# A change to a kernel

A Trainium2 kernel in Tile. Each change is traced through the code before it is run; then its result is given, and at the end why.

## The inputs

From the reference program:

~~~python
D_MODEL = 1024
BATCH = 1
SEQ = 512
DEPTH = 2
N_MIXERS = 2
S5_GROUP = 16
S5_GROUPS = D_MODEL // S5_GROUP
S5_STATE = 64
N_HEADS = 16
HEAD_DIM = D_MODEL // N_HEADS
IDX_HEADS = 8
IDX_DIM = 64
TOPK_MAX = 256
Q_BLOCK = 128
ROPE_THETA = 10000.0
D_FF = ((8 * D_MODEL // 3 + 255) // 256) * 256
N_S5 = (DEPTH + 1) // 2
N_DSA = DEPTH // 2
DSA_PROJ = 3 * D_MODEL + IDX_HEADS * IDX_DIM + IDX_DIM + IDX_HEADS
EPS = 1e-6
kernel_name = 'hybrid_s5_dsa_swiglu_trunk'
_drawn_inputs = setup_inputs
def setup_inputs(seed: int = 0) -> dict:
    key = jax.random.key(seed)
    ks = jax.random.split(key, 20)
    f32 = jnp.float32
    nrm = lambda k, shape, s: jax.random.normal(k, shape, f32) * s
    x = jax.random.normal(ks[0], (BATCH, SEQ, D_MODEL), f32)
    n_idx = jnp.arange(S5_STATE, dtype=f32)
    s5_lambda_re = -0.5 + nrm(ks[1], (N_S5, S5_GROUPS, S5_STATE), 0.01)
    s5_lambda_im = math.pi * n_idx[None, None, :] + nrm(ks[2], (N_S5, S5_GROUPS, S5_STATE), 0.01)
    s5_log_dt = jax.random.uniform(ks[3], (N_S5, S5_GROUPS), f32, math.log(1e-3), math.log(1e-1))
    s5_b_re = nrm(ks[4], (N_S5, S5_GROUPS, S5_STATE, S5_GROUP), (2 * S5_GROUP) ** -0.5)
    s5_b_im = nrm(ks[5], (N_S5, S5_GROUPS, S5_STATE, S5_GROUP), (2 * S5_GROUP) ** -0.5)
    s5_c_re = nrm(ks[6], (N_S5, S5_GROUPS, S5_GROUP, S5_STATE), (2 * S5_STATE) ** -0.5)
    s5_c_im = nrm(ks[7], (N_S5, S5_GROUPS, S5_GROUP, S5_STATE), (2 * S5_STATE) ** -0.5)
    s5_d = nrm(ks[8], (N_S5, D_MODEL), 1.0)
    s5_w_glu = nrm(ks[9], (N_S5, D_MODEL, 2 * D_MODEL), D_MODEL ** -0.5)
    dsa_w_in = nrm(ks[10], (N_DSA, D_MODEL, DSA_PROJ), D_MODEL ** -0.5)
    dsa_q_norm = 1.0 + nrm(ks[11], (N_DSA, HEAD_DIM), 0.02)
    dsa_k_norm = 1.0 + nrm(ks[12], (N_DSA, HEAD_DIM), 0.02)
    dsa_w_o = nrm(ks[13], (N_DSA, D_MODEL, D_MODEL), D_MODEL ** -0.5)
    ffn_w_gate_up = nrm(ks[14], (DEPTH, D_MODEL, 2 * D_FF), D_MODEL ** -0.5)
    ffn_w_down = nrm(ks[15], (DEPTH, D_FF, D_MODEL), D_FF ** -0.5)
    norm_mix = 1.0 + nrm(ks[16], (DEPTH, D_MODEL), 0.02)
    norm_ffn = 1.0 + nrm(ks[17], (DEPTH, D_MODEL), 0.02)
    return {'x': x, 's5_lambda_re': s5_lambda_re, 's5_lambda_im': s5_lambda_im, 's5_log_dt': s5_log_dt,
            's5_b_re': s5_b_re, 's5_b_im': s5_b_im, 's5_c_re': s5_c_re, 's5_c_im': s5_c_im,
            's5_d': s5_d, 's5_w_glu': s5_w_glu, 'dsa_w_in': dsa_w_in, 'dsa_q_norm': dsa_q_norm,
            'dsa_k_norm': dsa_k_norm, 'dsa_w_o': dsa_w_o, 'ffn_w_gate_up': ffn_w_gate_up,
            'ffn_w_down': ffn_w_down, 'norm_mix': norm_mix, 'norm_ffn': norm_ffn}
def setup_inputs(seed=0):
    import zlib
    import numpy as np
    out = dict(_drawn_inputs(seed))
    spreads = {}
    factors = {'s5_lambda_re': 8.0, 'dsa_q_norm': 8.0, 'dsa_k_norm': 8.0, 'norm_mix': 2.902}
    for name, (base, spread) in spreads.items():
        noise = np.random.default_rng([zlib.crc32(name.encode()), seed]).standard_normal(out[name].shape)
        drawn = base * np.exp(spread * noise) if base else spread * noise
        out[name] = jnp.asarray(drawn.astype(out[name].dtype))
    for name, factor in factors.items():
        out[name] = (out[name] * factor).astype(out[name].dtype)
    return out
~~~

## The kernel

This version passes the check below. Parts that the changes do not touch are left out, as marked.

~~~python
from contextlib import ExitStack
from functools import partial
import numpy as np
import concourse.bass as bass
import concourse.tile as tile
from concourse import mybir
from concourse.masks import make_identity
from concourse._compat import with_exitstack
F32 = mybir.dt.float32
F32R = mybir.dt.float32r
BF16 = mybir.dt.bfloat16
I32 = mybir.dt.int32
# ... lines 13 to 15 left out
PSUM = bass.MemoryType.PSUM
P = 128
D = 1024
S = 512
KT = D // P
FF = 2816
FT = FF // P
EPS = 1e-6
TB = S // P
G = 64
H16 = 16
SP = 64
GP = G // 2
T8 = 8
# ... lines 30 to 36 stand in the diff
LN2_LO = -2.12194440e-4
EXPC = (1.9875691500e-4, 1.3981999507e-3, 8.3334519073e-3, 4.1665795894e-2, 1.6666665459e-1, 5.0000001201e-1)
TWO_PI = 0.6366197723675814
PIO2 = (1.5703125, 4.837512969970703125e-4, 7.549789948768648e-8)
SINC = (-1.9515295891e-4, 8.3321608736e-3, -1.6666654611e-1)
COSC = (2.443315711809948e-5, -1.388731625493765e-3, 4.166664568298827e-2)
NH = 16
HD = 64
IH = 8
TOPK = 128
FILL = -1.0e30
GONE = -3.0e38
NEG = 2.0**100
AHEAD = 2
NA = 15
NB = 4
def rope_consts():
    inv = (10000.0 ** (-np.arange(0, HD, 2) / HD)).astype(np.float32)
    ang = np.arange(S, dtype=np.float32)[:, None] * inv[None, :]
# ... lines 56 to 61 stand in the diff
    def new(self, dt=F32):
        self.n += 1
        return self.pool.tile(self.shape, dt, name=f"{self.tag}{self.n}")
    def tt(self, a, b, op, out=None):
        out = self.new() if out is None else out
        self.eng.tensor_tensor(out, a, b, op=op)
        return out
    def mul(self, a, b, out=None):
        return self.tt(a, b, ALU.mult, out)
    def add(self, a, b, out=None):
        return self.tt(a, b, ALU.add, out)
    def sub(self, a, b, out=None):
        return self.tt(a, b, ALU.subtract, out)
    def ts(self, a, s1, s2, op0, op1=None, out=None):
        out = self.new() if out is None else out
        if op1 is None:
            self.eng.tensor_scalar(out, a, s1, None, op0=op0)
        else:
            self.eng.tensor_scalar(out, a, s1, s2, op0=op0, op1=op1)
        return out
    def stt(self, a, s, b, op0, op1, out=None):
# ... lines 83 to 128 stand in the diff
        self.mul(ar, br, t1)
        self.mul(ai, bi, t2)
        self.mul(ar, bi, t3)
        self.mul(ai, br, t4)
        return self.sub(t1, t2, outr), self.add(t3, t4, outi)
class Trunk:
    def __init__(self, tc, ctx):
        self.tc, self.nc = tc, tc.nc
        nc = tc.nc
        self.cp = ctx.enter_context(tc.tile_pool(name="const", bufs=1))
        self.xp = ctx.enter_context(tc.tile_pool(name="xp", bufs=1))
        self.hp = ctx.enter_context(tc.tile_pool(name="hp", bufs=1))
        self.wp = ctx.enter_context(tc.tile_pool(name="wp", bufs=3))
        self.ap = ctx.enter_context(tc.tile_pool(name="ap", bufs=1))
        self.tp = ctx.enter_context(tc.tile_pool(name="tp", bufs=2))
        self.pp = ctx.enter_context(tc.tile_pool(name="pp", bufs=4, space=PSUM))
        self.ident = self.cp.tile([P, P], F32, name="ident")
        make_identity(nc, self.ident)
        self.ones = self.cp.tile([P, P], F32, name="ones")
        nc.vector.memset(self.ones, 1.0)
        self.mean = self.cp.tile([P, 1], F32, name="mean")
        nc.vector.memset(self.mean, 1.0 / D)
        self.mhalf = self.cp.tile([P, 8], F32, name="mhalf")
        nc.vector.memset(self.mhalf, -0.5)
        self.x = None
        self.turn = 0
    def slot(self, tag, shape, name, dt=F32):
        return self.ap.tile(shape, dt, name=name, tag=tag)
    def scratch(self, k, shape, name, dt=F32):
        return self.xp.tile(shape, dt, name=name, tag=f"x{k}")
    def hslot(self, k, shape, name, dt=F32):
        return self.hp.tile(shape, dt, name=name, tag=f"h{k}")
    def tmp(self, tag, name=None):
        bufs = dict(A=2, B=2, ssq=1)[tag]
        return self.tp.tile([P, S], F32, name=name or tag, tag=tag, bufs=bufs)
    def acc(self, which=None):
        if which is None:
            self.turn = 1 - self.turn
            which = self.turn
        return self.pp.tile([P, S], F32, name=f"acc{which}", bufs=2)
    def tr(self):
        return self.pp.tile([P, S], F32, name="tr", bufs=2)
    def lg(self):
        return self.pp.tile([P, S], F32, name="lg", bufs=2)
    def wblock(self, src, nk, cols, lo_engine=None):
        nc = self.nc
        raw_t = self.wp.tile([P, KT * P], F32, name="w_raw", bufs=2)
        hi_t = self.wp.tile([P, KT * P], F32R, name="w_hi", bufs=3)
        lo_t = self.wp.tile([P, KT * P], F32R, name="w_lo", bufs=3)
        raw, hi, lo = (t[:, : nk * cols] for t in (raw_t, hi_t, lo_t))
        v = "p (k c) -> p k c"
        nc.sync.dma_start(out=raw.rearrange(v, k=nk), in_=src)
        nc.scalar.activation(hi, raw, AF.Copy)
        if lo_engine is None:
            nc.vector.tensor_tensor(lo, raw, hi, op=ALU.subtract)
        else:
            lo_engine.tensor_tensor(lo, raw, hi, op=ALU.subtract)
        return hi.rearrange(v, k=nk), lo.rearrange(v, k=nk)
    def mm3(self, out, whi, wlo, xx, start, stop):
        mm = self.nc.tensor.matmul
        mm(out, lhsT=whi, rhs=xx[:, 0], start=start, stop=False)
        mm(out, lhsT=whi, rhs=xx[:, 1], start=False, stop=False)
        mm(out, lhsT=wlo, rhs=xx[:, 0], start=False, stop=stop)
    def norm_split(self, gain):
# ... lines 193 to 195 left out
        for k in range(KT):
# ... lines 197 to 202 left out
            else:
                sq = self.tmp("A", "sq")
# ... lines 205 to 215 left out
    def rinv_bcast(self, rt):
# ... lines 217 to 220 left out
        pb = self.tr()
        nc.tensor.matmul(pb, lhsT=self.ones, rhs=diag, start=True, stop=True)
# ... lines 223 to 225 left out
    def ffn(self, gain, w_gu, w_dn, after=None):
# ... lines 227 to 232 left out
        for f in range(NA):
            a.append(("a", f))
        for f in range(NA, FT):
            a.append(("b", (f - NA) // 2, (f - NA) % 2))
        at, big = [], {}
        for f in range(FT):
            ps = []
            for off in (0, FF):
                whi, wlo = self.wblock(gu[:, :, off + f * P : off + (f + 1) * P], KT, P)
                pt = self.acc()
                for k in range(KT):
                    self.mm3(pt, whi[:, k], wlo[:, k], h[k], k == 0, k == KT - 1)
                ps.append(pt)
            g = self.tmp("A", "g")
            nc.vector.tensor_tensor(g, ps[0], rinv, op=ALU.mult)
            nc.scalar.activation(g, g, AF.Silu)
            u = self.tmp("B", "u")
            nc.vector.tensor_tensor(u, ps[1], rinv, op=ALU.mult)
            nc.vector.tensor_tensor(u, u, g, op=ALU.mult)
            if a[f][0] == "a":
                t = self.slot(f"a{f}", [P, 2, S], f"f{f}", F32R)
            else:
                _, i, j = a[f]
                if i not in big:
                    big[i] = self.slot(f"b{i}", [P, 2, 2, S], f"fb{i}", F32R)
                t = big[i][:, j]
            nc.scalar.activation(t[:, 0], u, AF.Copy)
            nc.vector.tensor_tensor(t[:, 1], u, t[:, 0], op=ALU.subtract)
            at.append(t)
        for d in range(KT):
            pt = self.acc()
            f0 = 0
            for n in (8, 7, 7):
                whi, wlo = self.wblock(dn[:, f0 : f0 + n, d * P : (d + 1) * P], n, P)
                for j in range(n):
                    f = f0 + j
                    self.mm3(pt, whi[:, j], wlo[:, j], at[f], f == 0, f == FT - 1)
                f0 += n
            if after is not None and d > 0:
                after(d - 1)
            nc.vector.tensor_tensor(self.x[d], pt, self.x[d], op=ALU.add)
# ... lines 274 to 286 stand in the diff
        hB = self.hslot(4, [P, 2, GP, H16], "hB")
        hC = self.hslot(5, [P, 2, GP, H16], "hC")
        Br, Bd, Bs = hB[:, 0], hB[:, 1], hC[:, 0]
        pst = [hC[:, 1].rearrange("p g h -> p (g h)").rearrange("p (k g) -> p k g", k=T8),
               self.tmp("ssq", "psti").rearrange("p (k g) -> p k g", k=T8)]
        Cst = self.hslot(6, [P, G, H16], "Cst")
        Csw = sp.tile([P, G, H16], F32, name="Csw")
        Dd = self.hslot(7, [P, D], "Dd")
        pwr = sp.tile([P, 9, GP], F32, name="pwr")
        pwi = sp.tile([P, 9, GP], F32, name="pwi")
        qr = sp.tile([P, T8, GP], F32, name="qr")
        qi = sp.tile([P, T8, GP], F32, name="qi")
        qs = sp.tile([P, T8, GP], F32, name="qs")
        ephr = sp.tile([P, 6, GP], F32, name="ephr")
        ephi = sp.tile([P, 6, 2, GP], F32, name="ephi")
        r8 = sp.tile([P, GP], F32, name="r8")
        lam = sp.tile([GP, 2, P], F32, name="lam")
        nc.sync.dma_start(out=lam[:, 0], in_=lre.rearrange("(gp g2) p -> gp (g2 p)", g2=2))
# ... lines 305 to 446 stand in the diff
            def tb(t):
                return t[:, gs].unsqueeze(2).to_broadcast(sh4)
            W = self.slot(f"a{8 + u % 2}", [P, 2, UGP, T8, H16], "W")
            k1 = self.scratch(0, sh4, "k1")
            k2 = self.scratch(1, sh4, "k2")
            V.tensor_tensor(k1, tb(Br), pw(qs), op=ALU.mult)
            V.tensor_tensor(k2, tb(Bs), pw(qi), op=ALU.mult)
# ... lines 454 to 483 stand in the diff
                n = 1 << i
                sh = [P, 2, UGP, n]
                e1t = sp.tile([P, 2, UGP, NCH // 2], F32, name="e1")
                e2t = sp.tile([P, 2, UGP, NCH // 2], F32, name="e2")
                e1, e2 = e1t[:, :, :, :n], e2t[:, :, :, :n]
                mr = ephr[:, i, gs].unsqueeze(1).unsqueeze(3).to_broadcast(sh)
                mi = ephi[:, i, :, gs].unsqueeze(3).to_broadcast(sh)
# ... lines 491 to 510 stand in the diff
            Eb = E[:, 0:1].to_broadcast(sh)
# ... lines 512 to 523 stand in the diff
            V.tensor_tensor(z2, z[:, ::-1], ES[:, ::-1], op=ALU.mult)
            for i in range(2):
                for g2 in range(2):
                    hs = slice(g2 * SP, (g2 + 1) * SP)
# ... lines 528 to 537 stand in the diff
                def tb(t):
# ... lines 539 to 556 stand in the diff
            yk = self.slot(f"a{u}", [P, 2, S], f"y{u}", F32R)
            pv = pt.rearrange("p (i c) -> p i c", c=NCH)
            hi = yk[:, 0].rearrange("p (c i) -> p i c", i=T8)
            lo = yk[:, 1].rearrange("p (c i) -> p i c", i=T8)
            AC.activation(hi, pv, AF.Copy)
# ... lines 562 to 593 stand in the diff
            r = self.slot(f"a{8 + t}", [P, D], f"xr{t}")
            nc.sync.dma_start(out=r, in_=xt[:, t])
            xr.append(r)
        self.x = []
        for k in range(KT):
            xk = self.xp.tile([P, S], F32, name=f"xk{k}", tag=f"x{k}")
            px = self.tr()
            for t in range(TB):
                PE.transpose(px[:, t * P : (t + 1) * P], xr[t][:, k * P : (k + 1) * P], ident)
            AC.activation(xk, px, AF.Copy)
            self.x.append(xk)
        for d in range(KT):
            ps = []
            for i in (1, 0):
                ps.append(glu_sum(d, i, cut[d, i], KT))
            sg = self.tmp("A", "sg")
            vl = self.tmp("B", "vl")
            V.tensor_tensor(sg, ps[0], part[d // 2][:, d % 2, 1], op=ALU.add)
            AC.activation(sg, sg, AF.Sigmoid)
            V.tensor_tensor(vl, ps[1], part[d // 2][:, d % 2, 0], op=ALU.add)
            V.tensor_tensor(vl, vl, sg, op=ALU.mult)
            V.tensor_tensor(self.x[d], self.x[d], vl, op=ALU.add)
        st.close()
    def rope(self, out, src, tab, t, nh, a, b):
        nc = self.nc
        H = HD // 2
        cosb = tab[:, t, 0:HD].unsqueeze(1).to_broadcast([P, nh, HD])
        nc.vector.tensor_tensor(a, src, cosb, op=ALU.mult)
        half = "p n (s d) -> p n s d"
        sinb = tab[:, t, HD : 2 * HD].rearrange("p (s d) -> p s d", s=2).unsqueeze(1).to_broadcast([P, nh, 2, H])
        nc.vector.tensor_tensor(b.rearrange(half, s=2), src.rearrange(half, s=2)[:, :, ::-1], sinb, op=ALU.mult)
        nc.vector.tensor_tensor(out, a, b, op=ALU.add)
    def dsa(self, gain, w_in, qg, kg, w_o, rope_ap):
        nc, tc = self.nc, self.tc
        V, PL, AC, PE = nc.vector, nc.gpsimd, nc.scalar, nc.tensor
        win = w_in.rearrange("(k p) f -> p k f", p=P)
        wo = w_o.rearrange("(k p) d -> p k d", p=P)
        st = ExitStack()
        sp = st.enter_context(tc.tile_pool(name="dsas", bufs=1, side="right", reuse_waits="tile"))
        h, rt = self.norm_split(gain)
        rtab = self.slot("b3", [P, 3, TB, 2 * HD], "rtab")
        nc.sync.dma_start(out=rtab[:, 0], in_=rope_ap.rearrange("(t p) c -> p t c", p=P))
        H = HD // 2
        for i, g in ((1, qg), (2, kg)):
            gbt = sp.tile([P, HD], F32, name=f"rope_g{i}")
            nc.sync.dma_start(out=gbt, in_=g.rearrange("(o d) -> o d", o=1).to_broadcast([P, HD]))
# ... lines 640 to 647 left out
        PL.affine_select(out=masks[0], in_=masks[0], compare_op=ALU.is_ge, fill=-NEG, base=0,
                         pattern=[[-1, P]], channel_multiplier=1)
        r2 = sp.tile([P, TB], F32, name="r2")
        V.tensor_tensor(r2, rt, rt, op=ALU.mult)
# ... lines 652 to 659 left out
        qi = [[big[:, 2 * e : 2 * e + 2] for e in range(2)]
              for big in (self.slot(f"b{i}", [P, 4, S], f"qi{i}", F32R) for i in range(2))]
        ki = self.slot("a12", [P, 2, S], "ki", F32R)
        def weights(c0, n):
            nk = min(KT, KT * P // n)
            out = []
            for k0 in range(0, KT, nk):
                m = min(nk, KT - k0)
                whi, wlo = self.wblock(win[:, k0 : k0 + m, c0 : c0 + n], m, n, PL)
                out += [(whi[:, j], wlo[:, j]) for j in range(m)]
            return out
        def project(w, t, n):
            pt = self.acc(proj_bank[0])
            ts = slice(t * P, (t + 1) * P)
# ... lines 674 to 709 left out
        def put_q(dst, ro, t, odd=1):
# ... lines 711 to 808 left out
        def outputs(s):
            if s == 2:
                return [self.slot(t, [P, 2, S], f"o{t}", F32R) for t in ("a10", "a11")]
            ob = self.slot({0: "b0", 1: "b1", 3: "b3"}[s], [P, 2, 2, S], f"ob{s}", F32R)
            return [ob[:, 0], ob[:, 1]]
        steps = [(s, b, i) for s in range(4) for b in range(TB) for i in range(4)]
# ... lines 815 to 829 left out
            sm = sp.tile([P, 1], F32, name="sm", bufs=4)
# ... lines 831 to 899 left out
        with tc.manual_schedule(engines={mybir.EngineType.PE}):
# ... lines 901 to 916 left out
        pt = self.tr()
# ... lines 918 to 947 left out
def kernel(**inputs):
# ... lines 949 to 957 left out
    for name, a in named.items():
        arrays[f"in_{name}_dram"] = a
        args.append(nc.dram_tensor(f"in_{name}_dram", a.shape, _mybir.dt.from_np(a.dtype), kind="ExternalInput").ap())
    for i, (shape, dtype) in enumerate(_OUTS):
        dt = _mybir.dt.from_np(_np.dtype(dtype))
        args.append(nc.dram_tensor(f"out_{i}_dram", shape, dt, kind="ExternalOutput").ap())
# ... lines 964 to 967 left out
~~~

## The check

Each version is built for the chip and then run in the instruction-level simulator with its race detector on. The run must end, and the outputs must be finite and agree with the reference within bounds. A version can fail by a data race, a semaphore race, a deadlock, NaN or inf, wrong values, a read of memory that it has not written, or a refusal by the build. The simulator fills memory that was never written with NaN and refuses most reads of bytes that still belong to an earlier tile. Tile gives a tile its slot at its first write; tiles of one tag take their slots in the order in which the code first writes them, while other ready work may be reordered; a deadlock over slots is found when the kernel is built. The race detector takes semaphore waits and drains, with what follows from them, as order. Queue order serves between TensorE's matmuls and transposes, except in the row-tile case below; on another engine it does not order a compute instruction's write after an earlier compute instruction's read, whatever the distance. It also counts as data races, when nothing orders them, two engines on one PSUM bank and 32-partition quadrant, reads included; two matmuls from different row tiles of one tiling mode into one bank and quadrant; and two Pool instructions in which different Q7 cores both read or both write the same 16 partitions, the cores being counted from each operand's start partition. A wait on an engine's compute instruction covers its earlier compute instructions. Most reads of SBUF or PSUM bytes last written under another tensor's name are refused, padding included.

## Change 1, to the kernel above

~~~diff
--- before.py
+++ after.py
@@ -30,7 +30,10 @@
 NCH = S // T8
 UN = 8
 UGP = GP // UN
-GLU_BLOCKS = (0, 0, 4, 4, 2, 2, 2, 2)
+GLU_BLOCKS = (0, 3, 3, 3, 2, 2, 2, 1)
+PIECES = ((0, 0), (1, 0), (2, 2), (4, 2), (3, 2), (4, 3), (5, 3), (4, 3))
+VADD = False
+GLO = False
 ROUND = 12582912.0
 LOG2E = 1.4426950408889634
 LN2_HI = 0.693359375
@@ -56,6 +59,16 @@
     cos = np.cos(ang).astype(np.float32)
     sin = np.sin(ang).astype(np.float32)
     return np.concatenate([cos, cos, -sin, sin], axis=1)
+def braid(*steps):
+    out, live = [None] * len(steps), list(enumerate(steps))
+    while live:
+        for it in list(live):
+            try:
+                next(it[1])
+            except StopIteration as e:
+                out[it[0]] = e.value
+                live.remove(it)
+    return out
 class Small:
     def __init__(self, eng, pool, shape, tag):
         self.eng, self.pool, self.shape, self.tag, self.n = eng, pool, list(shape), tag, 0
@@ -83,46 +96,82 @@
         out = self.new() if out is None else out
         self.eng.scalar_tensor_tensor(out, a, s, b, op0=op0, op1=op1)
         return out
-    def exp(self, x, out=None):
+    def exp_steps(self, x):
         x = self.ts(x, -87.0, 88.0, ALU.max, ALU.min)
+        yield
         n = self.ts(x, LOG2E, ROUND, ALU.mult, ALU.add)
+        yield
         self.ts(n, -ROUND, None, ALU.add, out=n)
+        yield
         r = self.stt(n, -LN2_HI, x, ALU.mult, ALU.add, x)
+        yield
         self.stt(n, -LN2_LO, r, ALU.mult, ALU.add, r)
+        yield
         ni = self.new(I32)
         self.eng.tensor_scalar(ni, n, 8388608.0, 127.0 * 8388608.0, op0=ALU.mult, op1=ALU.add)
         q = self.ts(r, EXPC[0], None, ALU.mult, out=n)
+        yield
         for cf in EXPC[1:] + (1.0,):
             self.stt(q, cf, r, ALU.add, ALU.mult, q)
-        return self.stt(q, 1.0, ni.bitcast(F32), ALU.add, ALU.mult, out)
-    def cos_sin(self, th):
+            yield
+        return self.stt(q, 1.0, ni.bitcast(F32), ALU.add, ALU.mult)
+    def exp(self, x):
+        return braid(self.exp_steps(x))[0]
+    def cos_sin_steps(self, th):
         n = self.ts(th, TWO_PI, ROUND, ALU.mult, ALU.add)
+        yield
         self.ts(n, -ROUND, None, ALU.add, out=n)
+        yield
         r = self.stt(n, -PIO2[0], th, ALU.mult, ALU.add)
+        yield
         self.stt(n, -PIO2[1], r, ALU.mult, ALU.add, r)
+        yield
         self.stt(n, -PIO2[2], r, ALU.mult, ALU.add, r)
+        yield
         r2 = self.mul(r, r)
+        yield
         s = self.ts(r2, SINC[0], SINC[1], ALU.mult, ALU.add)
+        yield
         k = self.ts(r2, COSC[0], COSC[1], ALU.mult, ALU.add)
+        yield
         m = self.ts(n, 0.25, ROUND, ALU.mult, ALU.add)
+        yield
         self.mul(s, r2, s)
+        yield
         self.mul(k, r2, k)
+        yield
         self.ts(m, -ROUND, None, ALU.add, out=m)
+        yield
         self.stt(s, SINC[2], r2, ALU.add, ALU.mult, s)
+        yield
         self.stt(k, COSC[2], r2, ALU.add, ALU.mult, k)
+        yield
         q = self.stt(m, -4.0, n, ALU.mult, ALU.add, m)
+        yield
         self.stt(s, 1.0, r, ALU.add, ALU.mult, s)
+        yield
         self.stt(k, -0.5, r2, ALU.add, ALU.mult, k)
+        yield
         aq = self.ts(q, -1.0, None, ALU.mult, out=n)
+        yield
         self.ts(k, 1.0, None, ALU.add, out=k)
+        yield
         self.tt(aq, q, ALU.max, aq)
+        yield
         cq = self.ts(aq, -1.0, 1.0, ALU.mult, ALU.add)
+        yield
         sq = self.ts(aq, -1.0, 2.0, ALU.mult, ALU.add)
+        yield
         self.mul(sq, q, sq)
+        yield
         c = self.mul(k, cq)
+        yield
         t = self.mul(s, sq)
+        yield
         s2 = self.mul(s, cq)
+        yield
         t2 = self.mul(k, sq)
+        yield
         return self.sub(c, t, c), self.add(s2, t2, s2)
     def cmul(self, ar, ai, br, bi, outr, outi, tmp):
         t1, t2, t3, t4 = tmp
@@ -274,13 +323,15 @@
         if after is not None:
             after(KT - 1)
     def s5(self, gain_row, x_ap, lre, lim, ldt, b_re, b_im, c_re, c_im, d_ap, w_glu):
-        nc = self.nc
+        nc, tc = self.nc, self.tc
         V, PL, AC, PE = nc.vector, nc.gpsimd, nc.scalar, nc.tensor
         ident = self.ident
-        tc = self.tc
         wg = w_glu.rearrange("(k p) f -> p k f", p=P)
         st = ExitStack()
         sp = st.enter_context(tc.tile_pool(name="s5s", bufs=1, side="right"))
+        manual = ExitStack()
+        E_ = mybir.EngineType
+        manual.enter_context(tc.manual_schedule(engines={E_.PE, E_.DVE, E_.Activation, E_.Pool}))
         U = [self.hslot(i, [P, 16, NCH], f"U{i}") for i in range(4)]
         def Ug(g):
             return U[g // 16][:, g % 16]
@@ -305,142 +356,180 @@
         nc.sync.dma_start(out=lam[:, 1], in_=lim.rearrange("(gp g2) p -> gp (g2 p)", g2=2))
         ldt2 = sp.tile([GP, 2], F32, name="ldt2")
         nc.sync.dma_start(out=ldt2, in_=ldt.rearrange("(gp g2) -> gp g2", g2=2))
-        bst = []
-        for i, a in enumerate((b_re, b_im)):
-            t = self.slot(f"b{i}", [GP, P, H16], f"braw{i}")
-            nc.sync.dma_start(out=t, in_=a.rearrange("(gp g2) p h -> gp (g2 p) h", g2=2))
-            bst.append(t)
-        xc = []
-        xv = x_ap.rearrange("(c j) d -> c j d", j=T8)
-        for j in range(T8):
-            t = self.slot(f"a{j}", [NCH, D], f"xc{j}")
-            nc.sync.dma_start(out=t, in_=xv[:, j])
-            xc.append(t)
+        bst = [self.slot(f"b{i}", [GP, P, H16], f"braw{i}") for i in range(2)]
+        xc = [self.slot(f"a{4 + j}", [P, D], f"xc{j}") for j in range(T8 // 2)]
+        xv = x_ap.rearrange("(c e j) d -> e c j d", e=2, j=T8 // 2)
+        def load_x(j):
+            for e in range(2):
+                nc.sync.dma_start(out=xc[j][e * NCH : (e + 1) * NCH], in_=xv[e, :, j])
         gb = self.slot("a12", [P, GP, 2, H16], "gb")
+        craw = self.slot("b2", [P, 8, 3, SP], "craw")
+        nc.sync.dma_start(out=bst[0], in_=b_re.rearrange("(gp g2) p h -> gp (g2 p) h", g2=2))
+        load_x(0)
+        nc.sync.dma_start(out=bst[1], in_=b_im.rearrange("(gp g2) p h -> gp (g2 p) h", g2=2))
         nc.sync.dma_start(out=gb.rearrange("p a b c -> p (a b c)"),
                           in_=gain_row.rearrange("(o d) -> o d", o=1).to_broadcast([P, D]))
-        craw = self.slot("b2", [P, 8, 3, SP], "craw")
+        for j in range(1, 4):
+            load_x(j)
         for i, a in ((0, c_re), (1, c_im), (2, c_re)):
             nc.sync.dma_start(out=craw[:, :, i], in_=a.rearrange("g h p -> (g h) p").rearrange("(q r) p -> r q p", q=8))
         nc.sync.dma_start(out=Dd, in_=d_ap.rearrange("(o d) -> o d", o=1).to_broadcast([P, D]))
         sgn = sp.tile([P, 1], F32, name="sgn")
         V.memset(sgn[:SP], 1.0)
         V.memset(sgn[SP:], -1.0)
+        warm = sp.tile([P, 1], F32, name="warm")
+        AC.activation(warm, self.mean, AF.Gelu_apprx_tanh)
+        NG = UGP * 2 * H16
+        CZ = [sp.tile([P, 2, UGP, 2, H16], F32, name=f"Cz{i}") for i in range(2)]
+        MM = [self.slot(f"a{10 + i}", [P, T8, NG], f"M{i}") for i in range(2)]
+        RT = self.scratch(7, [P, 2, UGP, NCH], "RT")
+        for i in range(2):
+            PL.memset(CZ[i], 0.0)
+            PL.memset(MM[i], 0.0)
+        PL.memset(RT, 0.0)
         ldb = sp.tile([GP, 2, SP], F32, name="ldb")
         V.tensor_copy(ldb, ldt2.unsqueeze(2).to_broadcast([GP, 2, SP]))
-        pp = self.tr()
+        pp = self.lg()
         PE.transpose(pp[:, 0:GP], lam[:, 0], ident[:GP, :GP])
         PE.transpose(pp[:, GP : 2 * GP], lam[:, 1], ident[:GP, :GP])
         PE.transpose(pp[:, 2 * GP : 3 * GP], ldb.rearrange("p a b -> p (a b)"), ident[:GP, :GP])
         prm = sp.tile([P, 3, GP], F32, name="prm")
         V.tensor_copy(prm.rearrange("p a b -> p (a b)"), pp[:, : 3 * GP])
-        sm = Small(V, sp, [P, GP], "sm")
-        cm = [sm.new() for _ in range(4)]
-        lr, li = prm[:, 0], prm[:, 1]
-        dt = sm.exp(prm[:, 2])
-        er = sm.exp(sm.mul(lr, dt))
-        co, si = sm.cos_sin(sm.mul(li, dt))
-        V.memset(pwr[:, 0], 1.0)
-        V.memset(pwi[:, 0], 0.0)
-        ar = sm.mul(er, co, pwr[:, 1])
-        ai = sm.mul(er, si, pwi[:, 1])
-        den = sm.mul(lr, lr, cm[0])
-        d2 = sm.mul(li, li, cm[1])
-        a1 = sm.ts(ar, -1.0, None, ALU.add)
-        rd = sm.add(den, d2, cm[2])
-        V.reciprocal(rd, rd)
-        fr = sm.mul(a1, lr)
-        t1 = sm.mul(ai, li, cm[0])
-        fi = sm.mul(ai, lr)
-        t2 = sm.mul(a1, li, cm[1])
-        sm.add(fr, t1, fr)
-        sm.sub(fi, t2, fi)
-        sm.mul(fr, rd, fr)
-        sm.mul(fi, rd, fi)
-        pwt = self.scratch(3, [P, 4, 4, GP], "pwt")
-        for k0, n in ((1, 1), (2, 2), (4, 4)):
-            sc = Small(V, sp, [P, n, GP], f"pw{n}_")
-            tmp = [pwt[:, i, :n] for i in range(4)]
-            mr = pwr[:, k0].unsqueeze(1).to_broadcast([P, n, GP])
-            mi = pwi[:, k0].unsqueeze(1).to_broadcast([P, n, GP])
-            sc.cmul(pwr[:, 1 : 1 + n], pwi[:, 1 : 1 + n], mr, mi,
-                    pwr[:, k0 + 1 : k0 + 1 + n], pwi[:, k0 + 1 : k0 + 1 + n], tmp)
-        sc = Small(V, sp, [P, T8, GP], "qf")
-        qt = self.scratch(4, [P, 2, T8, GP], "qt")
-        q3 = self.scratch(3, [P, 2, T8, GP], "q3")
-        sc.cmul(pwr[:, 0:T8], pwi[:, 0:T8], fr.unsqueeze(1).to_broadcast([P, T8, GP]),
-                fi.unsqueeze(1).to_broadcast([P, T8, GP]), qr, qi, [qt[:, 0], qt[:, 1], qs, q3[:, 0]])
-        V.tensor_tensor(qs, qr, qi, op=ALU.add)
+        ss = sp.tile([P, T8 // 2], F32, name="ss")
+        def square_tokens(j):
+            junk = self.slot("a14", [P, D], "junk")
+            AC.activation(junk, xc[j], AF.Square, accum_out=ss[:, j : j + 1])
         bi = self.scratch(2, [P, GP, H16], "bi")
         for i, t in ((0, Br), (1, bi)):
             pb = self.tr()
             for h in range(H16):
                 PE.transpose(pb[:, h * GP : (h + 1) * GP], bst[i][:, :, h], ident[:GP, :GP])
+            square_tokens(i)
+            AC.activation(t, pb.rearrange("p (h g) -> p g h", h=H16), AF.Copy)
             for g2 in range(2):
                 hs = slice(g2 * SP, (g2 + 1) * SP)
-                V.tensor_tensor(t[hs], pb[hs].rearrange("p (h g) -> p g h", h=H16), gb[hs, :, g2], op=ALU.mult)
-        V.tensor_tensor(Bs, Br, bi, op=ALU.add)
-        V.tensor_tensor(Bd, bi, Br, op=ALU.subtract)
-        e = er
-        for i in range(3):
-            e = sm.mul(e, e, r8 if i == 2 else e)
-        sg = Small(PL, sp, [P, GP], "sg")
-        cg = [sg.new() for _ in range(4)]
-        for i in range(3):
-            co, si = sg.cmul(co, si, co, si, ephr[:, 0] if i == 2 else co, ephi[:, 0, 1] if i == 2 else si, cg)
-        for i in range(1, 6):
-            sg.cmul(ephr[:, i - 1], ephi[:, i - 1, 1], ephr[:, i - 1], ephi[:, i - 1, 1], ephr[:, i], ephi[:, i, 1], cg)
-        PL.tensor_scalar(ephi[:, :, 0], ephi[:, :, 1], -1.0, None, op0=ALU.mult)
+                PL.tensor_tensor(t[hs], t[hs], gb[hs, :, g2], op=ALU.mult)
+        square_tokens(2)
+        square_tokens(3)
         for q in range(0, 8, 4):
             for i, t in ((0, Cst), (1, Csw)):
-                pc = self.tr()
+                pc = self.tr() if i else self.lg()
                 for k in range(4):
                     PE.transpose(pc[:, k * P : (k + 1) * P], craw[:, q + k, i : i + 2].rearrange("p a b -> p (a b)"), ident)
                 AC.activation(t[:, q * 8 : (q + 4) * 8].rearrange("p g h -> p (g h)"), pc, AF.Copy, scale=sgn)
-        for i in range(2):
-            for g2 in range(2):
-                src = slice(g2 * SP, (g2 + 1) * SP)
-                dst = slice(i * SP, (i + 1) * SP)
-                AC.activation(pst[0][dst, :, g2::2], pwr[src, 1 : 1 + T8], AF.Copy)
-                AC.activation(pst[1][dst, :, g2::2], pwi[src, 1 : 1 + T8], AF.Copy, scale=(-1.0, 1.0)[i])
-        V.tensor_tensor(Dd, Dd, gb.rearrange("p a b c -> p (a b c)"), op=ALU.mult)
-        dv = Dd.rearrange("p (g h) -> p g h", h=H16)
-        PL.affine_select(out=dv, in_=dv, compare_op=ALU.is_equal, fill=0.0, base=-(P - H16),
-                         pattern=[[0, G], [-1, H16]], channel_multiplier=1)
-        ss = sp.tile([NCH, T8], F32, name="ss")
-        for j in range(T8):
-            junk = self.slot("a14", [NCH, D], "junk")
-            AC.activation(junk, xc[j], AF.Square, accum_out=ss[:, j : j + 1])
+        sm = Small(V, sp, [P, GP], "sm")
+        cm = [sm.new() for _ in range(4)]
+        lr, li = prm[:, 0], prm[:, 1]
+        den = sm.mul(lr, lr, cm[0])
+        d2 = sm.mul(li, li, cm[1])
+        dt = sm.exp(prm[:, 2])
+        rd = sm.add(den, d2, cm[2])
+        V.reciprocal(rd, rd)
+        er, (co, si) = braid(sm.exp_steps(sm.mul(lr, dt)), sm.cos_sin_steps(sm.mul(li, dt)))
+        ar = sm.mul(er, co, pwr[:, 1])
+        ai = sm.mul(er, si, pwi[:, 1])
         V.tensor_scalar(ss, ss, 1.0 / D, EPS, op0=ALU.mult, op1=ALU.add)
-        rj = sp.tile([NCH, T8], F32, name="rj")
-        PL.tensor_tensor(rj, ss, self.mhalf[:NCH, :T8], op=ALU.pow)
-        def tokens(q):
-            xn = self.slot(("b0", "b1")[q % 2], [NCH, 8, T8, H16], "xn")
-            for j in range(T8):
-                i_ = xc[j][:, q * P : (q + 1) * P].rearrange("p (g h) -> p g h", h=H16)
-                if j % 4:
-                    AC.activation(xn[:, :, j], i_, AF.Copy, scale=rj[:, j : j + 1])
+        rj = sp.tile([P, T8 // 2], F32, name="rj")
+        PL.tensor_tensor(rj, ss, self.mhalf[:, : T8 // 2], op=ALU.pow)
+        PL.tensor_tensor(Bs, Br, bi, op=ALU.add)
+        PL.tensor_tensor(Bd, bi, Br, op=ALU.subtract)
+        sq2 = sm.new()
+        a2, a4 = ([sm.new(), sm.new()] for _ in range(2))
+        pwt = self.scratch(3, [P, 4, 4, GP], "pwt")
+        qwt = self.scratch(4, [P, 4, 4, GP], "qwt")
+        def times(tr, ti, s0, d0, n, mr, mi, tag, tmp):
+            sc = Small(V, sp, [P, n, GP], tag)
+            mr, mi = (m.unsqueeze(1).to_broadcast([P, n, GP]) for m in (mr, mi))
+            s, d = slice(s0, s0 + n), slice(d0, d0 + n)
+            t1, t2, t3, t4 = (tmp[:, i, :n] for i in range(4))
+            for o, x, y in ((t1, tr, mr), (t2, ti, mi), (t3, tr, mi), (t4, ti, mr)):
+                sc.mul(x[:, s], y, o)
+                yield
+            sc.sub(t1, t2, tr[:, d])
+            yield
+            sc.add(t3, t4, ti[:, d])
+            yield
+        def input_powers():
+            a1 = sm.ts(ar, -1.0, None, ALU.add)
+            t1 = sm.mul(ai, li, cm[0])
+            yield
+            fi = sm.mul(ai, lr)
+            fr = sm.mul(a1, lr)
+            t2 = sm.mul(a1, li, cm[1])
+            sm.add(fr, t1, fr)
+            yield
+            sm.sub(fi, t2, fi)
+            sm.mul(fr, rd, qr[:, 0])
+            yield
+            sm.mul(fi, rd, qi[:, 0])
+            mul = [ar, ai]
+            for n, nxt in ((1, a2), (2, a4), (4, None)):
+                if nxt is not None:
+                    sm.mul(mul[0], mul[0], cm[3])
+                    sm.mul(mul[1], mul[1], sq2)
+                    yield
+                yield from times(qr, qi, 0, n, n, *mul, f"qw{n}_", qwt)
+                if nxt is not None:
+                    sm.stt(mul[0], 2.0, mul[1], ALU.mult, ALU.mult, nxt[1])
+                    sm.sub(cm[3], sq2, nxt[0])
+                    yield
+                    mul = nxt
+            V.tensor_tensor(qs, qr, qi, op=ALU.add)
+        sq = [sm.new() for _ in range(2)]
+        cs = [(sm.new(), sm.new()) for _ in range(2)]
+        def rotation(co, si):
+            e = er
+            for i in range(8):
+                lv = i - 2
+                s2 = sm.mul(si, si, sq[i % 2])
+                o = (ephr[:, lv], ephi[:, lv, 1]) if lv >= 0 else cs[i]
+                yield
+                if lv >= 0:
+                    sm.stt(co, -2.0, si, ALU.mult, ALU.mult, ephi[:, lv, 0])
+                    yield
+                sm.stt(co, 2.0, si, ALU.mult, ALU.mult, o[1])
+                yield
+                sm.ts(s2, -2.0, 1.0, ALU.mult, ALU.add, o[0])
+                yield
+                if i < 3:
+                    e = sm.mul(e, e, r8 if i == 2 else e)
+                co, si = o
+        braid(input_powers(), rotation(co, si))
+        xn = [self.slot(f"b{1 - i}", [P, G // 2, T8 // 2, H16], f"xn{i}") for i in range(2)]
+        def normal(q):
+            for j in range(T8 // 2):
+                AC.activation(xn[q // 4][:, q % 4 * 8 : q % 4 * 8 + 8, j],
+                              xc[j][:, q * P : (q + 1) * P].rearrange("p (g h) -> p g h", h=H16),
+                              AF.Copy, scale=rj[:, j : j + 1])
+        def tokens(q, dve=()):
+            pu = self.tr()
+            for i in range(4):
+                g = q % 4 * 8 + 2 * i
+                PE.transpose(pu[:, i * P : (i + 1) * P], xn[q // 4][:, g : g + 2].rearrange("p g j h -> p (g j h)"), ident)
+            uv = U[q // 2][:, q % 2 * 8 : q % 2 * 8 + 8].rearrange("p (i g2) c -> p i g2 c", g2=2)
+            pv = pu.rearrange("p (i e c) -> p i e c", i=4, e=2)
+            for n, (g2, e) in enumerate(((0, 0), (0, 1), (1, 0), (1, 1))):
+                o, i_ = uv[e * NCH : (e + 1) * NCH, :, g2], pv[g2 * NCH : (g2 + 1) * NCH, :, e]
+                if n in dve:
+                    V.tensor_copy(o, i_)
                 else:
-                    V.tensor_scalar(xn[:, :, j], i_, rj[:, j : j + 1], None, op0=ALU.mult)
-            pu = self.tr()
-            for g in range(8):
-                PE.transpose(pu[:, g * NCH : (g + 1) * NCH], xn[:, g].rearrange("p j h -> p (j h)"), ident[:NCH, :NCH])
-            AC.activation(U[q // 2][:, (q % 2) * 8 : (q % 2 + 1) * 8].rearrange("p g c -> p (g c)"), pu, AF.Copy)
-        NG = UGP * 2 * H16
-        MM = []
-        CZ = []
-        for i in range(2):
-            m = self.slot(f"a{10 + i}", [P, T8, NG], f"M{i}")
-            PL.memset(m, 0.0)
-            MM.append(m)
-            cz = sp.tile([P, 2, UGP, 2, H16], F32, name=f"Cz{i}")
-            PL.memset(cz, 0.0)
-            CZ.append(cz)
-        RT = self.scratch(7, [P, 2, UGP, NCH], "RT")
-        PL.memset(RT, 0.0)
-        y = []
+                    AC.activation(o, i_, AF.Copy)
+        def powers():
+            V.tensor_copy(pwr[:, 2], a2[0])
+            V.tensor_copy(pwi[:, 2], a2[1])
+            for n, m in ((2, a2), (4, a4)):
+                for _ in times(pwr, pwi, 1, 1 + n, n, *m, f"pw{n}_", pwt):
+                    pass
+        def output_powers():
+            for i in range(2):
+                for g2 in range(2):
+                    src = slice(g2 * SP, (g2 + 1) * SP)
+                    dst = slice(i * SP, (i + 1) * SP)
+                    AC.activation(pst[0][dst, :, g2::2], pwr[src, 1 : 1 + T8], AF.Copy)
+                    AC.activation(pst[1][dst, :, g2::2], pwi[src, 1 : 1 + T8], AF.Copy, scale=(-1.0, 1.0)[i])
         sh4 = [P, UGP, T8, H16]
-        def unit_tables(u):
+        flat = "p s h -> p (s h)"
+        def tables(u):
             gs = slice(u * UGP, (u + 1) * UGP)
             def pw(t):
                 return t[:, ::-1, gs].rearrange("p k g -> p g k").unsqueeze(3).to_broadcast(sh4)
@@ -454,30 +543,49 @@
             V.tensor_tensor(W[:, 0], k1, k2, op=ALU.subtract)
             V.tensor_tensor(k2, tb(Bd), pw(qr), op=ALU.mult)
             V.tensor_tensor(W[:, 1], k1, k2, op=ALU.add)
+            return W
+        def turned(W):
             WT = self.slot("a12", [P, 2, UGP, P], "WT")
             for i in range(2):
                 pt = self.tr()
                 for j in range(UGP):
-                    PE.transpose(pt[:, j * P : (j + 1) * P], W[:, i, j].rearrange("p s h -> p (s h)"), ident)
+                    PE.transpose(pt[:, j * P : (j + 1) * P], W[:, i, j].rearrange(flat), ident)
                 AC.activation(WT[:, i].rearrange("p a b -> p (a b)"), pt, AF.Copy)
+            return WT
+        def chunk_inputs(u, WT):
+            ps = self.lg()
+            S4 = ps.rearrange("p (i g c) -> p i g c", i=2, g=UGP)
+            for i in range(2):
+                for j in range(UGP):
+                    for g2 in range(2):
+                        hs = slice(g2 * SP, (g2 + 1) * SP)
+                        PE.matmul(S4[hs, i, j], lhsT=WT[:, i, j, hs], rhs=Ug((u * UGP + j) * 2 + g2),
+                                  start=True, stop=True)
+            return S4
+        def spread(u):
             cz = CZ[u % 2]
             for i in range(2):
                 for g2 in range(2):
                     AC.activation(cz[g2 * SP : (g2 + 1) * SP, i, :, g2],
                                   Cst[i * SP : (i + 1) * SP, u * 8 + g2 : u * 8 + 8 : 2], AF.Copy)
+        def lags(u, W):
+            cz = CZ[u % 2]
             pk = self.tr()
             for j in range(UGP):
                 o = pk[:, j * 2 * H16 : (j + 1) * 2 * H16]
                 for i in range(2):
-                    PE.matmul(o, lhsT=W[:, i, j].rearrange("p s h -> p (s h)"),
-                              rhs=cz[:, i, j].rearrange("p a b -> p (a b)"), start=i == 0, stop=i == 1)
+                    PE.matmul(o, lhsT=W[:, i, j].rearrange(flat), rhs=cz[:, i, j].rearrange("p a b -> p (a b)"),
+                              start=i == 0, stop=i == 1)
+            return pk
+        def lags_out(u, pk):
             Kd = sp.tile([P, NG], F32, name="Kd", bufs=2)
             V.tensor_tensor(Kd, pk[:, :NG], Dd[:, u * NG : (u + 1) * NG], op=ALU.add)
             M = MM[u % 2]
             for i in range(T8):
                 nc.sync.dma_start(out=M[0 : (i + 1) * H16, i], in_=Kd[(T8 - 1 - i) * H16 : P])
+        def turns(u):
+            gs = slice(u * UGP, (u + 1) * UGP)
             E = self.tp.tile([P, 2, UGP, NCH], F32, name="E", tag="A")
-            ES = self.tp.tile([P, 2, UGP, NCH], F32, name="ES", tag="B")
             PL.memset(E[:, 0, :, 0:1], 1.0)
             PL.memset(E[:, 1, :, 0:1], 0.0)
             for i in range(6):
@@ -491,20 +599,18 @@
                 PL.tensor_tensor(e1, E[:, :, :, :n], mr, op=ALU.mult)
                 PL.tensor_tensor(e2, E[:, ::-1, :, :n], mi, op=ALU.mult)
                 PL.tensor_tensor(E[:, :, :, n : 2 * n], e1, e2, op=ALU.add)
+            return E
+        def turns_out(u, E):
+            gs = slice(u * UGP, (u + 1) * UGP)
+            ES = self.tp.tile([P, 2, UGP, NCH], F32, name="ES", tag="B")
             AC.activation(ES[:, 0], E[:, 1], AF.Copy)
             AC.activation(ES[:, 1], E[:, 1], AF.Copy, scale=-1.0)
             AC.activation(RT[:, u % 2, :, 1:], r8[:, gs].unsqueeze(2).to_broadcast([P, UGP, NCH - 1]), AF.Copy)
-            return WT, M, E, ES
-        def unit_scan(u, WT, M, E, ES):
-            ps = self.lg()
-            S4 = ps.rearrange("p (i g c) -> p i g c", i=2, g=UGP)
-            for i in range(2):
-                for j in range(UGP):
-                    for g2 in range(2):
-                        hs = slice(g2 * SP, (g2 + 1) * SP)
-                        PE.matmul(S4[hs, i, j], lhsT=WT[:, i, j, hs], rhs=Ug((u * UGP + j) * 2 + g2),
-                                  start=True, stop=True)
+            return ES
+        def scan(u, S4, E, ES):
             sh = [P, 2, UGP, NCH]
+            X = self.scratch(5 + u % 2, [P, UGP, 2, NCH], "X")
+            PL.memset(X[:, :, :, 0:1], 0.0)
             z1 = self.scratch(2, sh, "z1")
             z2 = self.scratch(3, sh, "z2")
             z = self.scratch(4, sh, "z")
@@ -512,12 +618,9 @@
             V.tensor_tensor(z1, S4, Eb, op=ALU.mult)
             V.tensor_tensor(z2, S4[:, ::-1], ES, op=ALU.mult)
             V.tensor_tensor(z1, z1, z2, op=ALU.add)
-            fl = "p i g c -> p (i g c)"
             for i in range(2):
                 V.tensor_tensor_scan(z[:, i].rearrange("p g c -> p (g c)"), RT[:, u % 2].rearrange("p g c -> p (g c)"),
                                      z1[:, i].rearrange("p g c -> p (g c)"), 0.0, ALU.mult, ALU.add)
-            X = self.scratch(5 + u % 2, [P, UGP, 2, NCH], "X")
-            PL.memset(X[:, :, :, 0:1], 0.0)
             z1 = self.scratch(2, sh, "z1")
             z2 = self.scratch(3, sh, "z2")
             V.tensor_tensor(z1, z, Eb, op=ALU.mult)
@@ -528,10 +631,8 @@
                     V.tensor_tensor(X[i * SP : (i + 1) * SP, :, g2, 1:], z1[hs, i, :, : NCH - 1],
                                     z2[hs, i, :, : NCH - 1], op=ALU.add)
             return X
-        def unit_out(u, X, M):
+        def readout(u, eng):
             VV = self.slot("a13", [P, 8, T8, H16], "VV")
-            Mv = M.rearrange("p i (g h) -> p i g h", h=H16)
-            yg = self.slot("a14", [NCH, T8, 8, H16], "yg")
             for b in range(2):
                 g0 = u * 8 + b * 4
                 v = VV[:, b * 4 : b * 4 + 4]
@@ -539,18 +640,25 @@
                     return t[:, g0 : g0 + 4].unsqueeze(2).to_broadcast(sh4)
                 def pw(t):
                     return t[:, :, g0 : g0 + 4].rearrange("p k g -> p g k").unsqueeze(3).to_broadcast(sh4)
-                k2 = self.scratch(1, sh4, "k2")
-                V.tensor_tensor(v, tb(Cst), pw(pst[0]), op=ALU.mult)
-                V.tensor_tensor(k2, tb(Csw), pw(pst[1]), op=ALU.mult)
-                V.tensor_tensor(v, v, k2, op=ALU.add)
-                py = self.acc()
-                for j in range(4):
-                    o = py[:NCH, j * P : (j + 1) * P]
-                    PE.matmul(o, lhsT=Ug(g0 + j), rhs=Mv[:, :, b * 4 + j], start=True, stop=False)
-                    PE.matmul(o, lhsT=X[:, b * 2 + j // 2, j % 2], rhs=v[:, j].rearrange("p i h -> p (i h)"),
-                              start=False, stop=True)
-                AC.activation(yg[:, :, b * 4 : b * 4 + 4].rearrange("p i g h -> p g i h"),
-                              py[:NCH].rearrange("p (g i h) -> p g i h", g=4, i=T8), AF.Gelu_apprx_tanh)
+                k3 = self.scratch(5 + max(u % 2, u == 0), sh4, "k3")
+                eng.tensor_tensor(v, tb(Cst), pw(pst[0]), op=ALU.mult)
+                eng.tensor_tensor(k3, tb(Csw), pw(pst[1]), op=ALU.mult)
+                (PL if VADD else eng).tensor_tensor(v, v, k3, op=ALU.add)
+            return VV
+        def outputs(u, b, X, VV):
+            Mv = MM[u % 2].rearrange("p i (g h) -> p i g h", h=H16)
+            py = self.acc()
+            for j in range(4):
+                o = py[:NCH, j * P : (j + 1) * P]
+                PE.matmul(o, lhsT=Ug(u * 8 + b * 4 + j), rhs=Mv[:, :, b * 4 + j], start=True, stop=False)
+                PE.matmul(o, lhsT=X[:, b * 2 + j // 2, j % 2], rhs=VV[:, b * 4 + j].rearrange("p i h -> p (i h)"),
+                          start=False, stop=True)
+            return py
+        def gelu(b, py, yg):
+            AC.activation(yg[:, :, b * 4 : b * 4 + 4].rearrange("p i g h -> p g i h"),
+                          py[:NCH].rearrange("p (g i h) -> p g i h", g=4, i=T8), AF.Gelu_apprx_tanh)
+        y = []
+        def out(u, yg):
             pt = self.tr()
             for i in range(T8):
                 PE.transpose(pt[:, i * NCH : (i + 1) * NCH], yg[:, i].rearrange("p g h -> p (g h)"), ident[:NCH, :NCH])
@@ -562,32 +670,90 @@
             V.tensor_tensor(lo, pv, hi, op=ALU.subtract)
             y.append(yk)
         part, cut = {}, {}
+        order = [(d, i) for d in reversed(range(KT)) for i in range(2)]
+        cuts = [u for u in range(UN) for _ in range(GLU_BLOCKS[u])]
+        cut.update(zip(order, cuts))
+        ready = []
+        def fetch():
+            n = len(ready)
+            if n < len(order):
+                d, i = order[n]
+                ready.append(self.wblock(wg[:, 0 : cuts[n], i * D + d * P : i * D + (d + 1) * P], cuts[n], P,
+                                         PL if GLO else None))
+        def glu_parts():
+            for n, (d, i) in enumerate(order):
+                whi, wlo = ready[n]
+                if d // 2 not in part:
+                    part[d // 2] = self.slot(f"b{d // 2}", [P, 2, 2, S], "part")
+                pt = self.acc()
+                for k in range(cuts[n]):
+                    self.mm3(pt, whi[:, k], wlo[:, k], y[k], k == 0, k == cuts[n] - 1)
+                    if k < cuts[n] - 1:
+                        yield
+                AC.activation(part[d // 2][:, d % 2, i], pt, AF.Copy)
+                fetch()
+                yield
         def glu_sum(d, i, k0, k1):
             whi, wlo = self.wblock(wg[:, k0:k1, i * D + d * P : i * D + (d + 1) * P], k1 - k0, P)
             pt = self.acc()
             for k in range(k0, k1):
                 self.mm3(pt, whi[:, k - k0], wlo[:, k - k0], y[k], k == k0, k == k1 - 1)
             return pt
-        def glu_part(d, i, k):
-            if d // 2 not in part:
-                part[d // 2] = self.slot(f"b{d // 2}", [P, 2, 2, S], "part")
-            AC.activation(part[d // 2][:, d % 2, i], glu_sum(d, i, 0, k), AF.Copy)
-            cut[d, i] = k
-        todo = [(d, i) for d in reversed(range(KT)) for i in range(2)]
+        fill = glu_parts()
+        def filler(n):
+            for _ in range(n):
+                next(fill, None)
+        normal(0)
         tokens(0)
-        tab = unit_tables(0)
+        spread(0)
+        E = turns(0)
+        W = tables(0)
+        WT = turned(W)
+        S4 = chunk_inputs(0, WT)
+        pk = lags(0, W)
+        ES = turns_out(0, E)
+        PL.tensor_tensor(Dd, Dd, gb.rearrange("p a b c -> p (a b c)"), op=ALU.mult)
+        dv = Dd.rearrange("p (g h) -> p g h", h=H16)
+        PL.affine_select(out=dv, in_=dv, compare_op=ALU.is_equal, fill=0.0, base=-(P - H16),
+                         pattern=[[0, G], [-1, H16]], channel_multiplier=1)
+        powers()
+        output_powers()
+        VV = readout(0, PL)
+        lags_out(0, pk)
+        normal(1)
+        tokens(1)
+        Wn = tables(1)
+        fetch()
+        fetch()
         for u in range(UN):
-            nxt = unit_tables(u + 1) if u + 1 < UN else None
-            if u == 0:
-                tokens(1)
-            X = unit_scan(u, *tab)
-            if u == 0:
-                for q in range(2, UN):
-                    tokens(q)
-            for _ in range(GLU_BLOCKS[u]):
-                glu_part(*todo.pop(0), u)
-            unit_out(u, X, tab[1])
-            tab = nxt
+            last = u + 1 == UN
+            X = scan(u, S4, E, ES)
+            pieces = GLU_BLOCKS[u] * u
+            fa, fb = PIECES[u]
+            filler(fa)
+            yg = self.slot("a14", [NCH, T8, 8, H16], "yg")
+            for b in range(2):
+                gelu(b, outputs(u, b, X, VV), yg)
+            if not last:
+                if u:
+                    Wn = tables(u + 1)
+                WT = turned(Wn)
+            filler(fb)
+            out(u, yg)
+            if not last:
+                S4 = chunk_inputs(u + 1, WT)
+                spread(u + 1)
+                pk = lags(u + 1, Wn)
+                E = turns(u + 1)
+                ES = turns_out(u + 1, E)
+                VV = readout(u + 1, V)
+                lags_out(u + 1, pk)
+                for q in range(2 * u + 2, min(2 * u + 4, UN)):
+                    normal(q)
+                if u + 2 < UN:
+                    tokens(u + 2)
+            filler(pieces - fa - fb)
+        manual.close()
         xr = []
         xt = x_ap.rearrange("(t p) d -> p t d", p=P)
         for t in range(TB):
~~~

### Trace

1. Hunks in order.
 - Constants: `GLU_BLOCKS`, `PIECES`, `VADD`, `GLO`.
 - `braid`, with `exp` and `cos_sin` as generators.
 - `s5`: manual schedule on PE, DVE, Activation and Pool.
 - Loads: `xc` becomes four [128, 1024] tiles on a4..a7.
 - Preparation: `Br`/`bi` go through an AC copy and a half-partition Pool multiply; power chains; `rotation`.
 - `xn` on b1/b0; `tokens` copies by quadrant pairs.
 - Unit work is split into `tables`, `turned`, `chunk_inputs`, `lags`, `turns`, `scan`, `readout`, `outputs`, `out`.
 - GLU partial sums become a generator. The Dd multiply moves to Pool, after `turned(0)`.

2. Token layout. `"(c e j) d -> e c j d"` puts token 8c+4e+j at partition 64e+c of `xc[j]`. The transpose of `xn[..][:, g : g + 2]` has rows 64·g2+16j+h and columns 64e+c. The copy sends rows of g2, columns of e, to `uv[e*64:(e+1)*64, :, g2]`, so row 64e+16j+h holds token 4e+j: the old order s·16+h. Last call, q=7: `xn[1]`, g = 24..30, `U[3][:, 8:16]`. Indices agree.

3. Power chains. `times(qr, qi, 0, n, n)` fills 1, then 2..3, then 4..7, with multipliers a, a2, a4; `cm[3]-sq2` and 2·re·im are the square. `powers()` fills 2, 3..4, 5..8. Entry 0 of `pwr` is now unwritten; the readers take 1:9 or 1+n, so nothing reads it. `rotation` reaches lv=0 at i=2 (angle ×8) and lv=5 at i=7, and `r8` gets e⁸ at i=2. The form 1−2s² amplifies rounding somewhat over eight doublings; on average like the angle itself, so no wrong values are shown.

4. Does the GLU generator read a `y` not made yet? Blocks sum to 16. At u=1 three blocks use `y[0]`; at u=5 blocks 11 and 12 use `y[0..4]`; at u=7 block 15 uses `y[0..6]`. Steps per trip are blocks×u (10 at u=5: 4+3+3), so each trip ends on a block boundary. Weights: two blocks fetched ahead against three hi/lo slots, with `fetch()` after a block's last matmul. The closing `glu_sum` for cut 7 covers k=7 alone. Closed.

5. Slots b0/b1. `part[1]` (b1) is first written at block 8, u=3; `xn[0]` is last read by `tokens(3)`, emitted at u=1. `part[0]` (b0) is first written at block 12's end, the tenth step of u=5, inside the last `filler(3)`, after `tokens(7)` of that trip. Both orders hold.

6. Slot a12. `WT = turned(W)` takes gb's slot, yet `PL.tensor_tensor(Dd, Dd, gb...` comes later. Can that lock? The AC copy into WT waits for gb's release, hence for Pool. Pool's work before the Dd multiply is memsets, half multiplies, `rj`, `Bs`, `Bd` and `turns(0)`, which need DVE, earlier AC copies and DMA. None needs WT. The wait is a line, not a cycle.

7. Scratch. k3 uses x6 for u=0 and 1, then x5 for 2, x6 for 3. X uses x5, x6, x5. `readout(2)` on x5 follows `outputs(0)`'s read of X by a whole trip; `readout(1)` on x6 precedes X(1). VV on a13 is rewritten after `outputs(u)`. z1, z2, z on x2..x4 follow bi, pwt and qwt, whose readers are emitted earlier. No stale name.

8. PSUM. An open `pt` meets two `py` tiles at most, with two slots in each of acc0 and acc1. `pk` holds one `tr` slot until `lags_out`, ahead of the next `tokens`. `pu` is read by AC alone, since `dve=()`. Two live tiles never share a bank, so no collision between two tiles.

9. Operands. `V.tensor_tensor(z1, S4, Eb)` has one PSUM input. X's half adds start `z1[hs]` and `z2[hs]` in one quadrant. Pool touches SBUF only. These are legal.

10. The Pool halves: `PL.tensor_tensor(t[hs], t[hs], gb[hs, :, g2], op=ALU.mult)` with hs = 64:128 for g2=1. Cores counted from the operand's start: core 0 takes 64..79, core 3 takes 112..127. A full-width Pool instruction gives 64..79 to core 4. So two such instructions use different cores on the same 16 partitions, and need a wait between them. The Trainium skill's GPSIMD page says consecutive Pool instructions are no barrier between the cores.

11. Which neighbours have one? After the last half multiply (i=1, g2=1) the next Pool instruction is `PL.tensor_tensor(rj, ss, self.mhalf[:, : T8 // 2], op=ALU.pow)`, over all 128 partitions. Its inputs are `ss` (DVE from AC squares of `xc`) and `mhalf` (memset long before). DVE before `ss` runs the `sm` chain on `prm`, which comes from PE transposes of `lam`. AC before the squares reads `pb` and `xc`. No link waits on the Pool multiply: the first reader of its result is `Bs`, after `rj`. Core 0 reads `t`/`gb` in 64..79 while core 4 reads `ss`/`mhalf` there; writes to `t` and `rj` pair the same way.

12. Before the halves stands `PL.memset(RT, 0.0)`, full width, writing 64..79 by core 4. The first half multiply waits for the AC copy of `pb`, which rests on DMA and PE transposes with `ident`, made earlier. RT's memset is not on that path: a second pair, write against write. The removed `V.tensor_tensor(t[hs], pb[hs]...)` was on DVE and had no such rule.

13. Does a data dependence cover it? Tile's semaphores follow tile accesses; rj/t and RT/t share no tile. `Bs` after `t` does have a true dependence, and a wait there covers the multiplies, but it comes after `rj`. Whether Tile adds a special wait for shifted Pool operands is unknown; no printed line does.

14. Weighing. Indices, slots, banks and the GLU generator hold up; the a12 wait is one-way. What stays open is the half-partition Pool multiply against full-width neighbours, RT's memset first and `rj` next, which the check's rule for Q7 cores counts as a data race whatever the bytes. The forecast is a data race there, less than certain because a special wait by Tile would make the version pass.

Verdict before the run: it fails with a data race (chance of passing: 46 in 100).

### Result

The version passed the check.

## Why change 1 passed

A near version deadlocked:

~~~text
DeadlockException: Deadlock detected!
Tile xr2_2112 (needed by I-2113, InstDMACopy from kernel.py::765) is waiting for a slot of tag 'a10' of pool 'ap' (bufs=1); all of that tag's slots are held by M0_145.
Tile xr3_2114 (needed by I-2115, InstDMACopy from kernel.py::765) is waiting for a slot of tag 'a11' of pool 'ap' (bufs=1); all of that tag's slots are held by M1_146.
Tile y4_1493 (needed by I-1494, InstActivation from kernel.py::671) is waiting for a slot of tag 'a4' of pool 'ap' (bufs=1); all of that tag's slots are held by xc0_117.
[cut]
~~~

From that version to this one:

~~~diff
--- before.py
+++ after.py
@@ -646,15 +646,13 @@
                 (PL if VADD else eng).tensor_tensor(v, v, k3, op=ALU.add)
             return VV
-        def within(u, b):
+        def outputs(u, b, X, VV):
             Mv = MM[u % 2].rearrange("p i (g h) -> p i g h", h=H16)
             py = self.acc()
             for j in range(4):
-                PE.matmul(py[:NCH, j * P : (j + 1) * P], lhsT=Ug(u * 8 + b * 4 + j), rhs=Mv[:, :, b * 4 + j],
-                          start=True, stop=False)
+                o = py[:NCH, j * P : (j + 1) * P]
+                PE.matmul(o, lhsT=Ug(u * 8 + b * 4 + j), rhs=Mv[:, :, b * 4 + j], start=True, stop=False)
+                PE.matmul(o, lhsT=X[:, b * 2 + j // 2, j % 2], rhs=VV[:, b * 4 + j].rearrange("p i h -> p (i h)"),
+                          start=False, stop=True)
             return py
-        def across(u, b, py, X, VV):
-            for j in range(4):
-                PE.matmul(py[:NCH, j * P : (j + 1) * P], lhsT=X[:, b * 2 + j // 2, j % 2],
-                          rhs=VV[:, b * 4 + j].rearrange("p i h -> p (i h)"), start=False, stop=True)
         def gelu(b, py, yg):
             AC.activation(yg[:, :, b * 4 : b * 4 + 4].rearrange("p i g h -> p g i h"),
@@ -735,8 +733,6 @@
             filler(fa)
             yg = self.slot("a14", [NCH, T8, 8, H16], "yg")
-            py = [within(u, b) for b in range(2)]
             for b in range(2):
-                across(u, b, py[b], X, VV)
-                gelu(b, py[b], yg)
+                gelu(b, outputs(u, b, X, VV), yg)
             if not last:
                 if u:
@@ -753,8 +749,8 @@
                 VV = readout(u + 1, V)
                 lags_out(u + 1, pk)
+                for q in range(2 * u + 2, min(2 * u + 4, UN)):
+                    normal(q)
                 if u + 2 < UN:
-                    normal(u + 2)
                     tokens(u + 2)
-                    W = Wn
             filler(pieces - fa - fb)
         manual.close()
~~~

The deciding spot is slots a4 to a7. `xc = [self.slot(f"a{4 + j}"` holds the raw tokens there until the last `normal(q)` reads them, and `out(4)` writes `y4` into a4 through `AC.activation(hi, pv, AF.Copy)`. Both run on Activation, whose order `manual_schedule` fixes, so every `normal` must stand before `out(4)`.

`for q in range(2 * u + 2, min(2 * u + 4, UN)):` does this: q = 2, 3 at u=0, 4, 5 at u=1, 6, 7 at u=2. The tiles `y0` to `y3` use a0 to a3, and `xc` is free two trips before `y4`.

The near version called `normal(u + 2)`, so `normal(6)` came in trip u=4, after `out(4)`, and `normal(7)` in u=5. I-1494, the Activation write of `y4`, then waits for `xc0`, whose remaining readers stand behind it on its own engine. The message names this: tag 'a4' held by `xc0_117`. The waits of `xr2` and `xr3` for M0 and M1 likely follow, since later `outputs` still read M. The deciding rule, program order on a manually scheduled engine against one slot per tag, comes from the code and the message.

Doing `normal` early is safe because `xn[0]` and `xn[1]` hold all eight q separately.

The trace in hindsight. Step 13 went wrong: "Tile's semaphores follow tile accesses; rj/t and RT/t share no tile." The lack of a printed wait was taken for a lack of order, and steps 10 to 12 were weighed as a likely race. The pass shows that the checker found no unordered conflicting pair there; likely Tile orders Pool operands of different start, though no printed line or message says how. The Q7 hazard itself is real on trn2; the forecast had no evidence that it was left unguarded.

No step checked the reuse of a4 to a7. Step 1 named them for `xc`, step 2 traced the layout of `xc`, step 5 checked only b0 and b1, and step 4, for `y`, only whether each tile existed before use. Setting `f"a{4 + j}"` beside `yk = self.slot(f"a{u}"` and listing the q of `normal` per trip would have shown the real risk, and its closure at u=2. The counts in steps 3, 4, 5 and 7 hold on recount. Step 12's second pair, RT's memset, gave no failure in the passing version.

To carry over. When a change fixes engine order by hand and reuses one-slot tags, list for each tag the trip of the old tile's last read and of the new tile's first write; if both are on one manually ordered engine, the read must be emitted first.
